# A change to a kernel

A Trainium2 kernel in raw Bass. Each change is traced through the code before it is run; then its result is given, and at the end why.

## The inputs

From the reference program:

~~~python
D_MODEL = 1024
BATCH = 1
SEQ = 512
DEPTH = 2
N_A_LAYERS = DEPTH // 2
N_B_LAYERS = DEPTH - N_A_LAYERS
SSM_GROUP = 16
SSM_GROUPS = D_MODEL // SSM_GROUP
SSM_STATE = 64
SSM_CHUNK = 128
DT_MIN = 1e-3
DT_MAX = 1e-1
HEAD_DIM = 64
N_HEADS = D_MODEL // HEAD_DIM
N_KV_HEADS = N_HEADS // 4
GQA_GROUP = N_HEADS // N_KV_HEADS
WINDOW = 128
ATTN_BLOCK = 128
ROPE_THETA = 500000.0
ROT_DIM = HEAD_DIM // 4
D_FF = 4 * D_MODEL
PLE_DIM = 256
RMS_EPS = 1e-6
NEG_INF = -1e30
RET_HEADS = 8
RET_DK = 64
RET_DV = 128
RET_CHUNK = 128
CONV_W = 1024
CONV_K = 3
MLA_HEADS = 8
MLA_NOPE = 128
MLA_ROPE = 64
MLA_DV = 128
Q_LORA = 384
KV_LORA = 256
ROPE_BASE = 10000.0
EPS = 1e-6
N_EVEN = (DEPTH + 1) // 2
N_ODD = DEPTH // 2
RET_QK = RET_HEADS * RET_DK
RET_V = RET_HEADS * RET_DV
EVEN_SPLITS = (RET_QK, RET_QK, RET_V, RET_V, CONV_W, CONV_W, CONV_W, CONV_W)
EVEN_IN = sum(EVEN_SPLITS)
EVEN_MIX = RET_V + CONV_W
MLA_QK = MLA_NOPE + MLA_ROPE
MLA_V = MLA_HEADS * MLA_DV
def setup_inputs(seed=0):
    out = dict(first_inputs(seed))
    for name, value in second_inputs(seed + 1).items():
        if name != "x":
            out[name + "_2"] = value
    return out
def setup_inputs(seed=0):
    import zlib
    import numpy as np
    out = dict(_drawn_inputs(seed))
    spreads = {}
    factors = {'norm_mix': 3.442,
     'ssm_lambda_re': 8.0,
     'kv_norm': 5.161,
     'attn_sinks': 3.323,
     'norm_ple': 8.0,
     'post_norm_2': 2.852,
     'even_conv_b_2': 8.0,
     'ret_gn_2': 5.016,
     'q_a_norm_2': 8.0,
     'kv_a_norm_2': 4.708}
    for name, (base, spread) in spreads.items():
        noise = np.random.default_rng([zlib.crc32(name.encode()), seed]).standard_normal(out[name].shape)
        drawn = base * np.exp(spread * noise) if base else spread * noise
        out[name] = __import__('jax').numpy.asarray(drawn.astype(out[name].dtype))
    for name, factor in factors.items():
        out[name] = (out[name] * factor).astype(out[name].dtype)
    return out
~~~

## The kernel

This version passes the check below. Parts that the changes do not touch are left out, as marked.

~~~python
from contextlib import ExitStack
import numpy as np
import concourse.bass as bass
from concourse import mybir
F32 = mybir.dt.float32
FR = mybir.dt.float32r
I32 = mybir.dt.int32
ALU = mybir.AluOpType
ACT = mybir.ActivationFunctionType
AX_X = mybir.AxisListType.X
P = 128
TOK = 512
# ... lines 13 to 27 left out
HD, NKV, GQA, WIN = 64, 4, 4, 128
NB = TOK // P
# ... lines 30 to 38 left out
PHASES = [
# ... lines 40 to 43 left out
    ("gate1", 8, 1), ("even", 56, 1), ("eout", 16, 1), ("odd", 6, 1), ("qb", 6, 2), ("kvb", 4, 4), ("mgate", 8, 1), ("oout", 8, 1),
]
N_OUT = {"eout": 8}
S0, SEG0, OUT0, NSTR, SEGS = {}, {}, {}, {}, {}
_s = _g = _o = 0
for _name, _n, _k in PHASES:
    S0[_name], SEG0[_name], OUT0[_name], NSTR[_name], SEGS[_name] = _s, _g, _o, _n, _k
# ... lines 51 to 62 left out
for _name, _n in [("ident", P), ("perm1", P), ("perm2", P), ("ones", P), ("half", 1),
                  ("eps", 1), ("halfpi", 1), ("sgn", 1), ("nsgn", 1), ("turn", 1), ("round", 1), ("inv", 1), ("gam", 4), ("zeta", RH), ("chunk", NC)]:
# ... lines 65 to 82 left out
        self.eng, self.sem, self.n, self.at = eng, sem, 0, None
# ... lines 84 to 94 left out
def program(nc, a):
    with ExitStack() as top:
        def sem(name):
            return top.enter_context(nc.semaphore(name))
# ... lines 99 to 153 left out
        cols = area(main, "cols", [P, 64])
# ... lines 155 to 188 left out
            part = area(st2, "part", [P, 2, TOK])
        with ExitStack() as st:
            qn = area(st, "qn", [P, MH, TOK])
            kn = area(st, "kn", [P, MH, TOK])
            qr = area(st, "qr", [P, 4, TOK])
            krz = area(st, "krz", [P, 2, TOK])
            kr = krz[:, 0, :]
            v3 = area(st, "v3", [P, NB, D])
            cm = area(st, "cm", [P, TOK])
            sm3 = area(st, "sm3", [P, SLOTS, TOK])
            with ExitStack() as st2:
                pair(st2, "L", 5)
            with ExitStack() as st2:
                sg3 = area(st2, "sg3", [P, KT, TOK])
        ytok = v3
        post1 = qr[:, 0:2, :].rearrange("p a b -> p (a b)")
        raw_in = [sem(f"raw_in{r}") for r in range(RING)]
        hi_ready = sem("hi_ready")
        lo_ready = sem("lo_ready")
        seg_done = sem("seg_done")
        evac = sem("evac")
        x_hi = sem("x_hi")
        x_lo = sem("x_lo")
        to_act = sem("to_act")
        to_dve = sem("to_dve")
        ssq_ready = sem("ssq_ready")
        sq_used = sem("sq_used")
        sq_made = sem("sq_made")
        hsq_made = sem("hsq_made")
        nrm_ps = sem("nrm_ps")
        nrm_std = sem("nrm_std")
        last_sq, tok_rc, nrm_bc = sem("last_sq"), sem("tok_rc"), sem("nrm_bc")
        acc_add = sem("acc_add")
        rope_ps = sem("rope_ps")
        part_zero = sem("part_zero")
        rope_done = sem("rope_done")
        rope_cos = sem("rope_cos")
        part_in = [sem("part_in0"), sem("part_in1")]
        vt_ps = sem("vt_ps")
        vt_done = sem("vt_done")
        v_bank, v_scale = sem("v_bank"), sem("v_scale")
        silu_done = sem("silu_done")
        dve_ch, act_ch = sem("dve_ch"), sem("act_ch")
        in_cst, in_lam, in_bc, in_x, in_d = sem("in_cst"), sem("in_lam"), sem("in_bc"), sem("in_x"), sem("in_d")
        in_h, in_pos, in_k = sem("in_h"), sem("in_pos"), sem("in_k")
        in_p = sem("in_p")
        in_pw = [sem("in_pw0"), sem("in_pw1")]
        ple_ps, ple_sb, ple_in = sem("ple_ps"), sem("ple_sb"), sem("ple_in")
# ... lines 237 to 243 stand in the diff
        c_ready = sem("c_ready")
        tn_ready, ang_made, ang_round = sem("tn_ready"), sem("ang_made"), sem("ang_round")
        u_gain, turns, w_ready = sem("u_gain"), sem("turns"), sem("w_ready")
        e_ready, e_used, et_ps, et_sb, v_ps, v_sb, vp, d_ready, z_ready, zp, s_ready = (
            sem(n) for n in ("e_ready", "e_used", "et_ps", "et_sb", "v_ps", "v_sb", "vp", "d_ready", "z_ready", "zp", "s_ready"))
        k_out = sem("k_out")
        t_flat = sem("t_flat")
        kst_ready, t_zero, g_ready, y_ps, yg_ready, yt_ps = (sem(n) for n in ("kst_ready", "t_zero", "g_ready", "y_ps", "yg_ready", "yt_ps"))
        toep = [sem("toep0"), sem("toep1")]
        sc_ps, sc_out, p_ready, pt_ps, pt_ready, o_ps, o_out = (sem(n) for n in ("sc_ps", "sc_out", "p_ready", "pt_ps", "pt_ready", "o_ps", "o_out"))
        rc_ready = sem("rc_ready")
        rk_ps, rs_ps, rk_sb, rs_sb, rkv_ps, rpv, r_ps, r_out = (
            sem(n) for n in ("rk_ps", "rs_ps", "rk_sb", "rs_sb", "rkv_ps", "rpv", "r_ps", "r_out"))
        def C(name):
            return cst[:, CC[name]]
        def gain(name, m):
            return gp[:, GC[name].start + m:GC[name].start + m + 1]
        eps = C("eps")
        M8, TN = 20, 21
        U1 = 8 * 2 * 2
        SUMS = 4
        PAIRS = U1 // 2
        U3 = MH * NB
        MSCALE = float(MN + MR) ** -0.5
        LAT_K = {"qb": 3, "kvb": 2}
        PT = 2 * KT
        PT_AT = (0, 1, 2, 4, 6, 8, 11, 14, PT)
        ple_park = nc.dram_tensor("ple_park", (2, KT, P, TOK), F32, kind="Internal").ap()
        squares = (sq, cy)
        def over(x, axis, n):
            x = x.unsqueeze(axis)
            shape = list(x.shape)
            shape[axis] = n
            return x.to_broadcast(shape)
        def by_group(x):
            return x.rearrange("p (g h) -> p g h", h=GH)
        def matrices(eng, ch, out, tr, pw, pi, first, x, z, gs, op):
            def pws(p):
                return over(p[:, first:first + ST, gs].rearrange("p r g -> p g r"), 3, GH)
            def mat(x):
                return over(x[:, gs, :], 2, ST)
            def cols4(x):
                return x.rearrange("p (g r h) -> p g r h", r=ST, h=GH)
            eng.tensor_tensor(cols4(out), pws(pw), mat(x), ALU.mult)
            last = eng.tensor_tensor(cols4(tr), pws(pi), mat(z), ALU.mult)
            if op is None:
                return last
            ch.link(last)
            return eng.tensor_tensor(out, out, tr, op)
        def toeplitz(eng, half, lags):
            eng.wait_ge(kst_ready, half + 1)
            eng.wait_ge(t_zero, 1)
            for t in lags:
                eng.dma_start(T[GH * (ST - 1 - t):P, half, GH * t:GH * (t + 1), :], kst[0:GH * (t + 1), half, :, :]).then_inc(toep[half], 16)
# ... lines 298 to 308 left out
        def token_block(half, n):
            return h[:, 4 * half:4 * half + 4, n * P:(n + 1) * P], ytok[:, n, half * TOK:(half + 1) * TOK].rearrange("p (m f) -> p m f", f=P)
        def by_token(x):
            return x.rearrange("p (c t) -> p c t", t=ST)
        def stats(un, k):
            return cols[:, 8 * (un % SLOTS1) + 2 * k:8 * (un % SLOTS1) + 2 * k + 2]
        def pair_stats(pair, k):
            s0 = 2 * pair % SLOTS1
            return cols[:, 8 * s0:8 * (s0 + 2)].rearrange("p (s k) -> p s k", s=2)[:, :, 2 * k:2 * k + 2]
        MX, NG, SUM, RC = range(4)
        finpre, eps2 = cols[:, 0:KT], cols[:, KT:KT + 1]
        tok_std, tok_rstd = cols[:, 48:48 + NB], cols[:, 48 + NB:48 + 2 * NB]
        acc2 = cu[:, 2:]
        v_rstd = cols[:, 56:56 + NB]
        tok_sum, tok_bias = (cols[:, 32:32 + NB], cols[:, 36:36 + NB]), cols[:, 40:40 + NB]
# ... lines 324 to 326 left out
        def _(sp):
# ... lines 328 to 384 left out
            def swaps_behind(t):
# ... lines 386 to 388 left out
                elif 1 < t - S0["q"] < KT:
                    m = t - S0["q"]
                    swap(2 + m, q1[:, m, :], 8, OUT0["q"] + m + 1)
                elif 0 <= t - S0["even"] < KT:
                    m = t - S0["even"]
                    swap(10 + m, (q2 if m < 4 else k2)[:, m % 4, :], 32, OUT0["even"] + m + 1)
                elif t == S0["even"] + KT + 3:
# ... lines 396 to 403 left out
            def ple_back(layer, first, seg):
                sp.wait_ge(seg_done, seg)
# ... lines 406 to 419 left out
            ple_back(0, P0, SEG0["glu"] + 16)
# ... lines 421 to 425 left out
                for r in range(RING):
                    next_strip(i, r)
            ple_back(1, P1, SEG0["wo"] + 8)
            with sp.Fori(P1 + 2, E0) as i:
                for r in range(RING):
                    next_strip(i, r)
            single_strips(E0, E1)
            with sp.Fori(E1, NS // RING) as i:
                for r in range(RING):
                    next_strip(i, r)
            for n in range(NB):
                sp.wait_ge(fin, n + 1)
                sp.dma_start(a["out"][n, :, TOK:D], ytok[:, n, TOK:D]).then_inc(out_sem, 16)
                sp.wait_ge(fin_low, n + 1)
                sp.dma_start(a["out"][n, :, 0:TOK], ytok[:, n, 0:TOK]).then_inc(out_sem, 16)
            sp.wait_ge(out_sem, 16 * 2 * NB)
        @block.gpsimd
        def _(pool):
            def clear(first, last):
                for lag in range(first, last):
                    done = nc.gpsimd.memset(T[:, lag // ST, GH * (lag % ST):GH * (lag % ST + 1), :], 0.0)
                return done
            clear(0, 5)
            pool.wait_ge(ang, 1)
            clear(5, 9)
            pool.wait_ge(e_ready, 1)
            clear(9, 2 * ST).then_inc(t_zero, 1)
            def low_strip(i, r):
                pool.wait_ge(hi_ready, RING * i + r + 1)
                for part in range(4):
                    cc = slice(part * D // 4, (part + 1) * D // 4)
                    last = nc.gpsimd.tensor_tensor(wlo[:, r, cc], raw[:, r, cc], whi[:, r, cc].bitcast(F32), ALU.subtract)
                last.then_inc(lo_ready, 1)
            pool.wait_ge(g_ready, NSL)
            low_strip(0, 0)
            low_strip(0, 1)
            pool.wait_ge(y_ps, 7)
            for r in range(2, RING):
                low_strip(0, r)
            I2, R2 = divmod(S0["q"] + 2, RING)
            with pool.Fori(1, I2) as i:
                for r in range(RING):
                    low_strip(i, r)
            for r in range(RING):
                if r == R2:
                    pool.wait_ge(rope_cos, 3)
                low_strip(I2, r)
            with pool.Fori(I2 + 1, NS // RING) as i:
# ... lines 474 to 482 stand in the diff
            got = [0]
            nrm = [0]
            xs = [0]
            def split_strip(t, seg, slot=None, turn=None):
                if slot is None:
                    slot, turn = t % RING, t // RING + 1
                act.wait_ge(raw_in[slot], 16 * turn)
                if not isinstance(seg, int) or seg > 0:
                    act.wait_ge(seg_done, seg)
                nc.scalar.activation(whi[:, slot, :], raw[:, slot, :], ACT.Copy).then_inc(hi_ready, 1)
            def ahead(name, l):
                t = S0[name] + l + LEAD
                if t < NS:
                    split_strip(t, SEG0[name] + SEGS[name] * l)
            def ahead_loop(name, i, j):
                t = S0[name] + j + LEAD
                split_strip(None, SEG0[name] + SEGS[name] * j + SEGS[name] * RING * i, t % RING, t // RING + 1 + i)
            def answer(ins):
                ins.then_inc(to_dve, 1)
            def asked():
                got[0] += 1
                act.wait_ge(to_act, got[0])
            def high(dst, m, src, scale=None):
                if scale is None:
                    nc.scalar.activation(X[dst][0][:, m, :], src, ACT.Copy).then_inc(x_hi, 1)
                else:
                    nc.scalar.activation(X[dst][0][:, m, :], src, ACT.Copy, scale=scale).then_inc(x_hi, 1)
                xs[0] += 1
            def root(n, bias=eps):
                nrm[0] += 1
                act.wait_ge(nrm_ps, nrm[0])
                nc.scalar.activation(std[:, :], ps[:, NRM, :], ACT.Sqrt, bias=bias, scale=1.0 / n).then_inc(nrm_std, 1)
            act.wait_ge(in_lam, 16)
            nc.scalar.activation(tab[:, 0, :], lam[:, 2, :], ACT.Exp).then_inc(tabs, 1)
            act.wait_ge(ang, 1)
            act.wait_ge(in_cst, 32)
            nc.scalar.activation(tab[:, 5, :], tab[:, 1, :], ACT.Exp)
            nc.scalar.activation(tab[:, 6, :], tab[:, 4, :], ACT.Sin)
            ch.link(nc.scalar.activation(tab[:, 7, :], tab[:, 4, :], ACT.Abs))
            nc.scalar.activation(tab[:, 8, :], tab[:, 7, :], ACT.Sin, bias=C("halfpi"), scale=-1.0).then_inc(tabs, 1)
            act.wait_ge(in_x, 16)
            nc.scalar.activation(S[:, :, :], u[:, :, :], ACT.Square).then_inc(sq_x, 1)
            act.wait_ge(sq_x, 1)
            act.wait_ge(in_d, 32)
            def gains(sl):
                for g in range(sl * SG, (sl + 1) * SG):
                    last = nc.scalar.activation(u[:, g, :], u[:, g, :], ACT.Copy, scale=gch[:, g:g + 1])
                last.then_inc(u_gain, 1)
            def angles(q, first, end):
                act.wait_ge(tn_ready, 1)
                for g in range(q * GQ + first, q * GQ + end):
                    last = nc.scalar.activation(Wc[:, g, :], C("chunk"), ACT.Copy, scale=tab[:, TN, g:g + 1])
# ... lines 535 to 545 left out
            def rotations(q):
                gs = slice(q * GQ, (q + 1) * GQ)
                act.wait_ge(turns, q + 1)
                nc.scalar.activation(Wsn[:, gs, :], Wc[:, gs, :], ACT.Sin, scale=C("turn"))
# ... lines 550 to 552 left out
                nc.scalar.activation(Wc[:, gs, :], Wc[:, gs, :], ACT.Sin, bias=C("halfpi"), scale=-2 * PI_IN).then_inc(w_ready, 1)
            def transposed(sl):
                for half in range(2):
                    act.wait_ge(et_ps, 2 * sl + half + 1)
                    nc.scalar.copy(ET[:, 4 * half:4 * half + 4, :], ps[:, 2 + half, :].rearrange("p (g n) -> p g n", g=4)).then_inc(et_sb, 1)
# ... lines 558 to 578 left out
            nc.scalar.activation(ssum[:, 1, :], ssum[:, 0, :], ACT.Sqrt, bias=eps, scale=1.0 / D).then_inc(std_x, 1)
# ... lines 580 to 626 left out
            def gelu(half):
                pair, b = half // 2, half % 2
                act.wait_ge(y_ps, half + 1)
                if pair >= 2:
                    act.wait_ge(yt_ps, pair - 1)
                nc.scalar.activation(yt[:, pair % 2, :, 4 * b:4 * b + 4, :], ps[:, half, :].rearrange("p (g t h) -> p t g h", g=4, t=ST),
                                     ACT.Gelu_apprx_tanh).then_inc(yg_ready, 1)
            def feature_highs(pair):
                act.wait_ge(yt_ps, pair + 1)
                nc.scalar.activation(X["B"][0][:, 2 * pair:2 * pair + 2, :].rearrange("p m (c t) -> p m c t", t=ST), features(pair), ACT.Copy).then_inc(x_hi, 2)
# ... lines 637 to 658 left out
            nc.scalar.activation(rsin[:, :], rsin[:, :], ACT.Sin, scale=C("half"))
            answer(nc.scalar.activation(rcos[:, :], rcos[:, :], ACT.Sin, bias=C("halfpi"), scale=-1.0))
            for m in range(KT):
# ... lines 662 to 665 left out
                act.wait_ge(seg_done, SEG0["glu"] + 2 * m + 1)
# ... lines 667 to 670 left out
            def mlp(layer):
                root(D)
                for kind, c in (("up", 0), ("up", 1), ("down", 0), ("up", 2), ("down", 1), ("up", 3), ("down", 2), ("down", 3)):
# ... lines 674 to 683 left out
                    elif c < CHUNKS - 1:
# ... lines 685 to 693 left out
            def gate(layer):
                ahead(f"gate{layer}", 0)
                root(D)
                for m in range(KT):
# ... lines 698 to 707 left out
                    else:
                        high("C", m, h[:, m, :], finpre[:, m:m + 1])
                        answer(nc.scalar.activation(cy[:, :], h[:, m, :], ACT.Square, scale=gain("fin", m)))
                if layer == 1:
                    act.wait_ge(seg_done, SEG0["even"])
# ... lines 713 to 716 left out
            act.wait_ge(seg_done, SEG0["kv"])
# ... lines 718 to 730 left out
            def exp1(pair):
                asked()
                for un in (2 * pair, 2 * pair + 1):
                    for n in range(2):
                        last = nc.scalar.activation(sm1[:, un % SLOTS1, n, :], sm1[:, un % SLOTS1, n, :], ACT.Exp, bias=stats(un, NG)[:, n:n + 1],
                                                    scale=float(HD) ** -0.5, accum_out=stats(un, SUM)[:, n:n + 1])
                answer(last)
            def norm1(pair):
                un = 2 * pair
                act.wait_ge(rc_ready, pair + 1)
                for n in range(2):
                    last = nc.scalar.activation(sm1[:, un % SLOTS1, n, 0:256], sm1[:, un % SLOTS1, n, 0:256], ACT.Copy, scale=stats(un, RC)[:, n:n + 1])
# ... lines 743 to 773 left out
            nc.scalar.activation(sq[:, :], ps[:, SX, :], ACT.Sqrt, bias=eps, scale=1.0 / D).then_inc(nrm_std, 1)
            for l in range(2, 8):
                ahead("even", l)
            def values(name, half, dst, turn, seg):
                if half == 0:
                    act.wait_ge(evac, OUT0[name] + 8)
                    act.wait_ge(v_scale, turn + 1)
                for n in range(NB):
                    if n < NB - 1:
                        act.wait_ge(v_bank, (NB - 1) * (2 * turn + half) + n + 1)
                    else:
                        act.wait_ge(seg_done, seg)
                    nc.scalar.activation(dst[:, n, half * TOK:(half + 1) * TOK], ps[:, (OUT0[name] + 8 + NB * half + n) % RING, :], ACT.Copy,
                                         scale=v_rstd[:, n:n + 1]).then_inc(evac, 1)
            for l in range(8):
                ahead("even", 8 + l)
                if l % 4 == 3:
                    values("even", l // 4, v2, 0, SEG0["even"] + 8 + l + 1)
# ... lines 792 to 798 left out
            for t in range(8):
# ... lines 800 to 809 left out
                answer(nc.scalar.activation(cy[:, :], cu[:, 0:TOK], ACT.Identity, bias=gain("cb", t), scale=gain("cw", t)))
# ... lines 811 to 818 left out
            act.wait_ge(seg_done, SEG0["eout"])
# ... lines 820 to 829 left out
            act.wait_ge(seg_done, SEG0["eout"] + 2 * KT)
# ... lines 831 to 833 left out
            nc.scalar.activation(tok_std, ps[:, SZ, 0:NB], ACT.Sqrt, bias=eps, scale=1.0 / D).then_inc(nrm_std, 1)
            act.dma_start(cm[:, :], a["cm"]).then_inc(in_cm, 16)
            ahead("odd", 0)
            for m in range(KT):
                asked()
                high("A", m, h[:, m, :], gain("pre1", m))
                if m >= 2:
                    act.wait_ge(sq_used, m - 1)
                nc.scalar.activation(squares[m % 2][:, :], h[:, m, :], ACT.Square).then_inc(sq_made, 1)
            root(D)
            O0 = OUT0["odd"]
            for m in range(5):
                ahead("odd", 1 + m)
                act.wait_ge(evac, O0 + 1 + m + 1)
                high("L", m, kn[:, m, :], gain("qa", m) if m < 3 else gain("kva", m - 3))
                answer(nc.scalar.activation(ev[:, 0, :] if m == 4 else sq[:, :], kn[:, m, :], ACT.Square))
                if m == 3:
                    root(QL)
            for l in range(NSTR["qb"]):
                ahead("qb", l)
            root(KL)
            for l in range(NSTR["kvb"]):
                ahead("kvb", l)
                if l >= 2:
                    values("kvb", l - 2, v3, 1, SEG0["kvb"] + 4 * (l + 1))
            def exp3(un):
                n, q0 = (un % NB + 1) * P, 8 * (un % SLOTS)
                asked()
                answer(nc.scalar.activation(sm3[:, un % SLOTS, 0:n], sm3[:, un % SLOTS, 0:n], ACT.Exp, bias=cols[:, q0 + 1:q0 + 2],
                                            scale=MSCALE, accum_out=cols[:, q0 + 2:q0 + 3]))
            def gates(m):
                act.wait_ge(evac, OUT0["mgate"] + m + 1)
                nc.scalar.activation(sg3[:, m, :], sg3[:, m, :], ACT.Silu).then_inc(silu_done, 1)
            exp3(0)
            exp3(1)
            for un in range(U3):
                n = (un % NB + 1) * P
                if un + 2 < U3:
                    exp3(un + 2)
                act.wait_ge(pt_ps, U1 + un + 1)
                nc.scalar.copy(ev[:, un % 2, 0:n], ps[:, 2 + un % 2, 0:n]).then_inc(pt_ready, 1)
                if un % NB == 0 and un:
                    gates(un // NB - 1)
                if un % NB == 1 and un > NB:
                    act.wait_ge(o_out, un // NB)
                    high("C", un // NB - 1, sg[:, :])
                if un % NB == 2:
                    ahead("mgate", un // NB)
            act.wait_ge(sc_ps, PAIRS + U3)
            act.dma_start(post1, a["post1"].partition_broadcast(P)).then_inc(in_post, 16)
# ... lines 884 to 892 stand in the diff
                    continue
                half = l // 4
                for n in range(NB):
                    if n < NB - 1:
                        act.wait_ge(v_bank, (NB - 1) * (4 + half) + n + 1)
                    else:
                        act.wait_ge(seg_done, SEG0["oout"] + l + 1)
                    nc.scalar.activation(sm3[:, n, :], ps[:, (OUT0["oout"] + NB * half + n) % RING, :], ACT.Square,
                                         accum_out=tok_sum[half][:, n:n + 1]).then_inc(tok_sq, 1)
                    if half:
# ... lines 903 to 911 stand in the diff
            nrm = [0]
            def product(slot, k, bank, xh, xl, first, last):
                w = slice(k * P, (k + 1) * P)
                out = ps[:, bank, :]
                nc.tensor.matmul(out, whi[:, slot, w], xh, start=first, stop=False)
                nc.tensor.matmul(out, whi[:, slot, w], xl, start=False, stop=False)
                return nc.tensor.matmul(out, wlo[:, slot, w], xh, start=False, stop=last)
            def short_strip(name, l, per, k_tiles, x, xt, x0=0, banks=None, low=x_lo):
                slot = (S0[name] + l) % RING
                pe.wait_ge(lo_ready, S0[name] + l + 1)
                for q in range(per):
                    o = OUT0[name] + per * l + q
                    bank = o % RING if banks is None else banks[q]
                    if o >= RING:
                        pe.wait_ge(evac, o - RING + 1)
                    for k in range(k_tiles):
                        pe.wait_ge(low, xt + x0 + k + 1)
                        last = product(slot, q * k_tiles + k, bank, X[x][0][:, x0 + k, :], X[x][1][:, x0 + k, :], k == 0, k == k_tiles - 1)
                    last.then_inc(seg_done, 1)
            pe.wait_ge(in_d, 32)
            pe.wait_ge(in_cst, 32)
            def transpose_inputs(sl):
                pe.wait_ge(e_ready, sl + 1)
                for half in range(2):
                    if sl:
                        pe.wait_ge(et_sb, 2 * sl - 1 + half)
                    for g in range(4):
                        last = nc.tensor.transpose(ps[:, 2 + half, g * P:(g + 1) * P], E[:, sl % 2, 4 * half + g, :], C("ident"))
                    last.then_inc(et_ps, 1)
            def kernel_products(sl, first, end):
                for g in range(first, end):
                    gg = sl * SG + g
                    last = nc.tensor.matmul(ps[:, gg // 32, gg % 32 * GH:(gg % 32 + 1) * GH], E[:, sl % 2, g, :], bC[:, 0, gg * GH:(gg + 1) * GH],
                                            start=True, stop=True)
                if end == SG:
                    last.then_inc(e_used, 1)
            def ple_product(i):
                layer, m = 1 - i // KT, i % KT
                pe.wait_ge(in_p, 32)
                pe.wait_ge(in_pw[layer], 32)
                if i == 0:
                    pe.wait_ge(ss_x, 1)
                if i >= 3:
                    pe.wait_ge(ple_sb, i - 2)
                weights = (raw[:, m // 4, :], late_w[m // 4])[layer]
                for k in range(2):
                    w = m % 4 * 2 + k
                    last = nc.tensor.matmul(ps[:, PLE_BANK[i % 3], :], weights[:, w * P:(w + 1) * P], raw[:, 2 + layer, k * TOK:(k + 1) * TOK],
                                            start=(k == 0), stop=(k == 1))
# ... lines 961 to 1027 left out
            def glu_part(l, first, end):
# ... lines 1029 to 1034 left out
                if end == KT:
                    last.then_inc(seg_done, 1)
# ... lines 1037 to 1042 left out
            def strip(name, l, j, x, xt, step=1, each=None):
# ... lines 1044 to 1052 left out
                last.then_inc(seg_done, 1)
            def first_strips(name, n, x, xt, step=1, each=None):
                pe.wait_ge(lo_ready, S0[name] + n)
                pe.wait_ge(evac, OUT0[name] + n - RING)
                for k in range(KT):
                    pe.wait_ge(x_lo, xt + step * k + 1)
                    for l in range(n):
                        last = product((S0[name] + l) % RING, k, (OUT0[name] + l) % RING, X[x][0][:, k, :], X[x][1][:, k, :], k == 0, k == KT - 1)
                        if k == KT - 1:
                            last.then_inc(seg_done, 1)
                    if each is not None:
                        each(k)
            def strip_part(name, l, part, x, bank=NRM, ahead=0):
# ... lines 1066 to 1071 left out
                if part == 3:
                    last.then_inc(seg_done, 1)
# ... lines 1074 to 1077 left out
            def odd_strips():
                pe.wait_ge(lo_ready, S0["odd"] + 2)
                pe.wait_ge(evac, OUT0["odd"] + 2 - RING)
                for k in range(KT):
# ... lines 1082 to 1089 left out
                    for slot, out in at:
                        last = nc.tensor.matmul(out, whi[:, slot, w], xl, start=False, stop=(k == KT - 1))
                        if k == KT - 1:
                            last.then_inc(seg_done, 1)
# ... lines 1094 to 1115 left out
            def token_norm():
# ... lines 1117 to 1126 left out
                for j in range(NB):
                    last = nc.tensor.matmul(ps[:, SY, j * P:(j + 1) * P], tok_rstd[:, j:j + 1].to_broadcast([P, P]), C("ident"), start=True, stop=True)
# ... lines 1129 to 1156 left out
            def query_half(m, half, part):
                strip_part("q", m, 2 * half + part, "C", QB[m % 2], 1)
# ... lines 1159 to 1188 left out
            def out_part(l, k):
# ... lines 1190 to 1196 left out
                if k == KT - 1:
                    last.then_inc(seg_done, 1)
# ... lines 1199 to 1208 left out
            for pair in range(PAIRS):
                m, half = 2 + (pair + 1) // 2, (pair + 1) % 2
                if pair % 2 == 1 and pair + 2 < PAIRS:
                    scores1(pair + 2)
                if m < KT:
                    query_half(m, half, 0)
# ... lines 1215 to 1228 left out
                if m < KT:
                    query_half(m, half, 1)
# ... lines 1231 to 1249 left out
            def value_strip(name, l, half, x, x0, tiles, first, last, o0=8, xt=None):
                slot = (S0[name] + l) % RING
                pe.wait_ge(lo_ready, S0[name] + l + 1)
                for n in range(NB):
                    o = OUT0[name] + o0 + NB * half + n
                    if xt is not None and half == 0:
# ... lines 1256 to 1265 left out
                    if n == NB - 1:
                        done.then_inc(seg_done, SEGS[name])
                    elif last:
                        done.then_inc(v_bank, 1)
# ... lines 1270 to 1307 left out
            for l in range(32):
# ... lines 1309 to 1312 left out
                elif l % 8 == 2:
                    ret_keys_values(jp)
                elif l % 8 == 3:
                    ret_out(jp, 0)
                elif l % 8 == 4:
                    norm(sq[:, :])
                    ret_out(jp, 1)
                elif l % 8 == 5:
                    norm(sq[:, :])
            with pe.Fori(0, 2) as i:
                for j in range(8):
# ... lines 1324 to 1332 left out
                    last.then_inc(seg_done, 1)
# ... lines 1334 to 1391 left out
            for l in range(8):
                value_strip("oout", l, l // 4, "C", l % 4 * 2, 2, l % 4 == 0, l % 4 == 3, 0, XT["oo"])
        @block.vector
        def _(dve):
# ... lines 1396 to 1408 left out
            def reduce_angle(x, k):
                ch.link(V.tensor_scalar(k, x, 1.0 / TWO_PI, ROUND, ALU.mult, ALU.add))
                ch.link(V.tensor_scalar(k, k, ROUND, None, ALU.subtract))
                for part in (PI_A, PI_B, PI_C):
                    ch.link(V.scalar_tensor_tensor(x, k, -part, x, ALU.mult, ALU.add))
# ... lines 1414 to 1421 left out
            V.tensor_tensor(den, t1, t2, ALU.add)
# ... lines 1423 to 1426 left out
            ch.link(V.tensor_tensor(cr, t1, t2, ALU.add))
# ... lines 1428 to 1433 left out
            ch.link(V.tensor_scalar(t1, th, ST / TWO_PI, ROUND, ALU.mult, ALU.add))
            V.scalar_tensor_tensor(tn, t1, ROUND, tn, ALU.subtract, ALU.subtract).then_inc(tn_ready, 1)
            def cmul(o_r, o_i, a_r, a_i, b_r, b_i, s1, s2):
# ... lines 1437 to 1441 left out
                ch.link(V.tensor_tensor(o_i, s1, s2, ALU.add))
# ... lines 1443 to 1468 left out
            def scan(sl):
# ... lines 1470 to 1475 left out
                ch.link(V.tensor_tensor(z1[:, :], z1[:, :], z2[:, :], ALU.add))
                dve.wait_ge(d_ready, sl + 1)
                V.tensor_tensor_scan(z2[:, :], dec[:, :, :].rearrange("p g c -> p (g c)"), z1[:, :], 0.0, ALU.mult, ALU.add).then_inc(z_ready, 1)
# ... lines 1479 to 1486 left out
            def inputs(sl):
# ... lines 1488 to 1493 left out
                matrices(V, ch, E[:, sl % 2, :, :].rearrange("p g n -> p (g n)"), bt[:, :], pEr, sEi, 0, b1, b2, gs, ALU.add).then_inc(e_ready, 1)
            def outputs(sl):
# ... lines 1496 to 1504 left out
                elif sl >= 4:
# ... lines 1506 to 1509 left out
                matrices(V, ch, out_place(sl).rearrange("p g n -> p (g n)"), second_place(sl).rearrange("p g n -> p (g n)"), pwr, pwi, 1,
                         by_group(bC[:, 0, :]), by_group(bC[:, 1, :]), gs, None if sl < 2 * SUMS else ALU.add).then_inc(g_ready, 1)
# ... lines 1512 to 1517 left out
            V.tensor_reduce(ssum[:, 0, :], ps[:, NRM, :].rearrange("p (g c) -> p c g", c=NC), AX_X, ALU.add).then_inc(ss_x, 1)
# ... lines 1519 to 1527 left out
            def kernel_diagonal(b):
                dve.wait_ge(in_k, 16)
                dve.wait_ge(k_out, b + 1)
                V.tensor_tensor(kst[0:GH, b, :, :], kst[0:GH, b, :, :], skip[:, b, :, :], ALU.add).then_inc(kst_ready, 1)
# ... lines 1532 to 1554 left out
            def out_ready(name, o, ends=1):
                dve.wait_ge(seg_done, SEG0[name] + ends * (o + 1))
# ... lines 1557 to 1570 left out
            def add_square(last):
                dve.wait_ge(acc_add, adds[0])
                V.tensor_tensor(acc[:, :], acc[:, :], sq[:, :], ALU.add).then_inc(ssq_ready if last else acc_add, 1)
# ... lines 1574 to 1581 left out
            def rotate(n, src, dst, cos, sin, s1, s2):
# ... lines 1583 to 1585 left out
                V.tensor_tensor(dst, s1, s2, ALU.add).then_inc(rope_done, 1)
            def rotate_first(n, src, dst, part_bank, cos, sin, s1):
# ... lines 1588 to 1590 left out
                V.tensor_tensor(dst, part_bank, s1, ALU.add).then_inc(rope_done, 1)
            def rotate_by(n, src, dst, part_bank, cos, sin, s1, s2):
# ... lines 1593 to 1595 left out
                V.tensor_tensor(dst, s1, s2, ALU.add).then_inc(rope_done, 1)
# ... lines 1597 to 1615 left out
            for m in range(KT + 1):
# ... lines 1617 to 1626 left out
                if m < KT:
                    dve.wait_ge(evac, OUT0["glu"] + 2 * m + 2)
                    ask(V.tensor_tensor(h[:, m, :], h[:, m, :], ev[:, 0, :], ALU.add))
                    dve.wait_ge(to_act, asks[0])
            def mlp(layer):
                root()
                for kind, c in (("up", 0), ("up", 1), ("down", 0), ("up", 2), ("down", 1), ("up", 3), ("down", 2), ("down", 3)):
                    name = f"{kind}{layer}_{c}"
                    if kind == "up":
                        x = X[HIDDEN[layer][c % 2]]
                        with dve.Fori(0, 8 // RING) as i:
                            for j in range(RING):
                                o = RING * i + j
                                dve.wait_ge(seg_done, SEG0[name] + o + 1)
# ... lines 1641 to 1644 left out
                    elif c < CHUNKS - 1:
                        with dve.Fori(0, 8 // RING) as i:
                            for j in range(RING):
                                o = RING * i + j
                                dve.wait_ge(seg_done, SEG0[name] + o + 1)
                                V.tensor_tensor(h[:, o, :], bank(name, j), h[:, o, :], ALU.add).then_inc(evac, 1)
                    else:
                        dve.wait_ge(evac, OUT0[name])
                        start_sum()
                        for m in range(KT):
                            out_ready(name, m)
                            V.tensor_tensor(h[:, m, :], bank(name, m), h[:, m, :], ALU.add).then_inc(evac, 1)
# ... lines 1657 to 1660 left out
            def gate(layer):
# ... lines 1662 to 1669 left out
                def finish(m):
# ... lines 1671 to 1674 left out
                    else:
                        low("C", m, h[:, m, :], finpre[:, m:m + 1])
                        answered()
                        ch.link(V.tensor_tensor(acc2, acc2, cy[:, :], ALU.add))
                for m in range(KT + 1):
# ... lines 1680 to 1683 left out
                    if m < KT:
# ... lines 1685 to 1687 left out
                        ask(V.tensor_tensor(h[:, m, :], h[:, m, :], ev[:, 1, :], ALU.add))
# ... lines 1689 to 1695 left out
            dve.wait_ge(seg_done, SEG0["kv"])
# ... lines 1697 to 1707 left out
            def masked_max(pair):
# ... lines 1709 to 1712 left out
                V.tensor_tensor(sm1[:, s0:s0 + 2, :, 0:256], ps[:, 0:2, :].rearrange("p b (n k) -> p b n k", n=2), over(msk, 1, 2), ALU.add).then_inc(sc_out, 1)
# ... lines 1714 to 1751 left out
            for m in range(KT):
                out_ready("wo", m)
                V.tensor_tensor(h[:, m, :], bank("wo", m) if m >= 2 else ps[:, QB[m], :], h[:, m, :], ALU.add).then_inc(evac, 1)
# ... lines 1755 to 1761 left out
            for m in range(KT):
                dve.wait_ge(hsq_made, m + 1)
                ch.link(V.tensor_tensor(acc[:, :], acc[:, :], hsq[:, m, :], ALU.add))
            V.scalar_tensor_tensor(acc2, acc[:, :], EPS, acc2, ALU.mult, ALU.add).then_inc(ssq_ready, 2)
# ... lines 1766 to 1773 left out
            def token_columns(x, sums):
                ch.link(V.tensor_tensor(sums.rearrange("p (n k) -> p n k", n=NB), x.rearrange("p (n k) -> p n k", n=NB), over(C("ident"), 1, NB), ALU.mult))
                V.tensor_reduce(v_rstd, sums.rearrange("p (n k) -> p n k", n=NB), AX_X, ALU.add).then_inc(v_scale, 1)
# ... lines 1777 to 1816 left out
            def states(jp):
# ... lines 1818 to 1820 left out
                for n in range(2, NB):
                    last = V.scalar_tensor_tensor(acc[:, n * P:(n + 1) * P], acc[:, (n - 1) * P:n * P], gam,
                                                  ps[:, SX, (n - 1) * P:n * P], ALU.mult, ALU.add)
# ... lines 1824 to 1833 left out
            for k in range(8):
# ... lines 1835 to 1846 left out
                ch.link(V.scalar_tensor_tensor(cy[:, :], cu[:, 1:TOK + 1], gain("cw", 8 + k), cy[:, :], ALU.mult, ALU.add))
                ch.link(V.scalar_tensor_tensor(cy[:, :], cu[:, 2:TOK + 2], gain("cw", 16 + k), cy[:, :], ALU.mult, ALU.add))
# ... lines 1849 to 1875 left out
            V.reciprocal(tok_rstd, tok_std).then_inc(tok_rc, 1)
# ... lines 1877 to 1883 left out
            for m in range(KT):
                ask(V.tensor_tensor(h[:, m, :], h[:, m, :], ev[:, m % 2, :], ALU.add))
# ... lines 1886 to 1892 left out
            for m in range(5):
# ... lines 1894 to 1900 left out
                if m == 1:
# ... lines 1902 to 1904 left out
                    for b in range(2):
                        r, z = slice(64 * b, 64 * b + 64), slice(64 - 64 * b, 128 - 64 * b)
                        V.memset(krz[z, b, :], 0.0)
                        last = V.tensor_tensor(krz[r, b, :], ev[r, 0, :], ev[r, 1, :], ALU.add)
                    last.then_inc(rope_done, 1)
            V.tensor_tensor(acc[:, :], sq[:, :], ev[:, 0, :], ALU.add).then_inc(ssq_ready, 1)
            dve.wait_ge(rope_done, 19)
            for o in range(12):
                scaled("qb", o, qn[:, o, :] if o < 8 else qr[:, o - 8, :], by=sg)
            root(sq)
            dve.wait_ge(x_lo, xs[0])
            for l in range(NSTR["kvb"]):
                for o in range(4 * l, min(4 * l + 4, 8)):
                    scaled("kvb", o, kn[:, o, :], by=sq)
                if l == 0:
                    token_columns(sq[:, :], ev[:, 0, :])
                    dve.wait_ge(v_scale, 2)
                rotate_by(4 + l, qr[:, l, :], qr[:, l, :], ps[:, SX + l % 2, :], rcos[:, :], rsin[:, :], ev[:, 0, :], ev[:, 1, :])
                dve.wait_ge(rope_done, 20 + l)
            dve.wait_ge(evac, OUT0["mgate"])
            dve.wait_ge(in_cm, 16)
            def masked_max3(un):
                n, q0 = (un % NB + 1) * P, 8 * (un % SLOTS)
                dve.wait_ge(sc_ps, PAIRS + un + 1)
                V.tensor_tensor(sm3[:, un % SLOTS, 0:n], ps[:, un % 2, 0:n], cm[:, TOK - n:TOK], ALU.add).then_inc(sc_out, 1)
                dve.wait_ge(sc_out, PAIRS + un + 1)
                ch.link(V.tensor_reduce(cols[:, q0:q0 + 1], sm3[:, un % SLOTS, 0:n], AX_X, ALU.max))
                ask(V.tensor_scalar(cols[:, q0 + 1:q0 + 2], cols[:, q0:q0 + 1], -MSCALE, None, ALU.mult))
            def normed3(un):
                n, q0 = (un % NB + 1) * P, 8 * (un % SLOTS)
                answered()
                ch.link(V.reciprocal(cols[:, q0 + 3:q0 + 4], cols[:, q0 + 2:q0 + 3]))
                V.tensor_scalar(sm3[:, un % SLOTS, 0:n], sm3[:, un % SLOTS, 0:n], cols[:, q0 + 3:q0 + 4], None, ALU.mult).then_inc(p_ready, 1)
            def gated(hh):
                dve.wait_ge(o_ps, KT + hh + 1)
                dve.wait_ge(silu_done, 8 + hh + 1)
                V.tensor_tensor(sg[:, :], ps[:, SX + hh % 2, :], sg3[:, hh, :], ALU.mult).then_inc(o_out, 1)
            masked_max3(0)
            masked_max3(1)
            for un in range(U3):
                if un + 2 < U3:
                    if un + 2 >= SLOTS:
                        dve.wait_ge(pt_ps, U1 + un + 3 - SLOTS)
                    masked_max3(un + 2)
                normed3(un)
                if un % NB == 1 and un > NB:
                    gated(un // NB - 1)
                if un % NB == 2 and un > NB:
                    low("C", un // NB - 1, sg[:, :])
                if un % NB == NB - 1:
                    dve.wait_ge(h_ps, un // NB + 1)
                    V.tensor_copy(h[:, un // NB, :], ps[:, SZ, :]).then_inc(h_sb, 1)
                    scaled("mgate", un // NB, sg3[:, un // NB, :], at=NRM)
            gated(MH - 1)
            dve.wait_ge(o_out, MH)
# ... lines 1960 to 1966 stand in the diff
            V.tensor_scalar(tok_bias, tok_sum[0], 1.0 / D, EPS, ALU.mult, ALU.add).then_inc(tok_eps, 1)
            for n in range(NB):
                token_output(1, n)
                dve.wait_ge(tok_root, n + 1)
                V.reciprocal(tok_rstd[:, n:n + 1], tok_std[:, n:n + 1]).then_inc(tok_inv, 1)
                dve.wait_ge(tok_inv, n + 1)
                dve.wait_ge(evac, OUT0["oout"] + NB + n + 1)
                x, y = token_block(1, n)
                V.scalar_tensor_tensor(y, y, tok_rstd[:, n:n + 1], x, ALU.mult, ALU.add).then_inc(fin, 1)
            assert xs[0] == XT["oo"] + 8
        return nc
def constants():
    f = np.float32
    cst = np.zeros((P, NCC), f)
    cst[:, CC["ident"]] = np.eye(P)
    cst[:, CC["ones"]] = 1.0
    m1, m2 = (np.zeros((P, P), f) for _ in range(2))
    for m, n in ((m1, 8), (m2, 32)):
        for b in (0, 64):
            for d in range(n):
                m[b + d + n, b + d], m[b + d, b + d + n] = 1.0, 1.0
    cst[:, CC["perm1"]], cst[:, CC["perm2"]] = m1, m2
    cst[:, CC["half"]] = np.where(np.arange(P) % 64 < 32, -1.0, 1.0)[:, None]
    cst[:, CC["eps"]] = EPS
    cst[:, CC["halfpi"]] = np.pi / 2
    cst[:, CC["sgn"]] = np.where(np.arange(P) < 64, 1.0, -1.0)[:, None]
    cst[:, CC["nsgn"]] = -cst[:, CC["sgn"]]
    cst[:, CC["turn"]] = 2 * PI_IN * cst[:, CC["sgn"]]
    cst[:, CC["round"]] = ROUND
    cst[:, CC["chunk"]] = np.arange(NC)[None, :]
    inv = (f(10000.0) ** (-np.arange(0, MR, 2, dtype=f) / f(MR))).astype(f)
    cst[:, CC["inv"]] = inv[np.arange(P) % 32][:, None]
    lg = np.log1p(-np.exp2(-5.0 - np.arange(RH)))
    k = np.arange(P)
    cst[:, CC["zeta"]] = np.exp(lg[None, :] * (P - 1.0 - k[:, None])) * RDK ** -0.5
    for j in range(4):
        cst[:, CC["gam"].start + j] = np.exp(lg[2 * j + (k >= 64)] * P)
    rel = k[None, :] - k[:, None]
    rmask = np.where(rel[:, None, :] >= 0, np.exp(lg[None, :, None] * np.maximum(rel, 0)[:, None, :]), 0.0) * RDK ** -0.5
    xi = np.stack([np.exp(lg[2 * j + (k >= 64)][:, None] * (k[None, :] + 1.0)) for j in range(4)], 1)
    inv1 = (f(500000.0) ** (-np.arange(0, 16, 2, dtype=f) / f(16))).astype(f)
    ang = (np.arange(TOK, dtype=f)[None, :] * inv1[:, None]).astype(f)
    rope1 = np.zeros((P, 2, TOK), f)
    rope1[:, 0] = 1.0
    for b in (0, 64):
        for q in (0, 8):
            rope1[b + q:b + q + 8, 0], rope1[b + q:b + q + 8, 1] = np.cos(ang), (1.0 if q else -1.0) * np.sin(ang)
    kj, qi = np.arange(256)[None, :], k[:, None] + P
    band = (kj <= qi) & (qi - kj < WIN)
# ... lines 2016 to 2029 left out
def layouts(v):
# ... lines 2031 to 2057 left out
    w["oout"] = value_strips(v["odd_w_out_2"][0], 2)
    def cols(x):
# ... lines 2060 to 2064 left out
    gpack = np.concatenate([cols(g[n]) if n != "sink" else np.broadcast_to(v["attn_sinks"][0][heads][None, :], (P, 16)) for n in GC], 1)
# ... lines 2066 to 2098 left out
~~~

## The check

Each version is built for the chip and then run in the instruction-level simulator with its race detector on. The run must end, and the outputs must be finite and agree with the reference within bounds. A version can fail by a data race, a semaphore race, a deadlock, NaN or inf, wrong values, a read of memory that it has not written, or a refusal by the build. The simulator fills memory that was never written with NaN and refuses most reads of bytes that still belong to an earlier tile.

## Change 1, to the kernel above

~~~diff
--- before.py
+++ after.py
@@ -237,7 +237,7 @@
         ple_out = [sem(f"ple_out{b}") for b in range(3)]
         in_a1, in_rt, in_cm = sem("in_a1"), sem("in_rt"), sem("in_cm")
         fin, out_sem = sem("fin"), sem("out_sem")
-        fin_low, y_scaled, in_post = sem("fin_low"), sem("y_scaled"), sem("in_post")
+        fin_low, in_post = sem("fin_low"), sem("in_post")
         tok_sq, tok_eps, tok_root, tok_inv = sem("tok_sq"), sem("tok_eps"), sem("tok_root"), sem("tok_inv")
         h_ps, h_sb = sem("h_ps"), sem("h_sb")
         tabs, ang, sq_x, ss_x, ss_ps, std_x, u_ready = (sem(n) for n in ("tabs", "ang", "sq_x", "ss_x", "ss_ps", "std_x", "u_ready"))
@@ -474,9 +474,9 @@
                 for r in range(RING):
                     low_strip(i, r)
             for n in range(NB):
-                pool.wait_ge(y_scaled, n + 1)
+                pool.wait_ge(tok_inv, n + 1)
                 x, y = token_block(0, n)
-                nc.gpsimd.tensor_tensor(y, x, y, ALU.add).then_inc(fin_low, 1)
+                nc.gpsimd.scalar_tensor_tensor(y, y, tok_rstd[:, n:n + 1], x, ALU.mult, ALU.add).then_inc(fin_low, 1)
         @block.scalar
         def _(act):
             ch = Chain(act, act_ch)
@@ -884,9 +884,7 @@
             gates(MH - 1)
             act.wait_ge(o_out, MH)
             high("C", MH - 1, sg[:, :])
-            def scaled_half(n):
-                act.wait_ge(tok_inv, n + 1)
-                nc.scalar.activation(ytok[:, n, 0:TOK], ytok[:, n, 0:TOK], ACT.Copy, scale=tok_rstd[:, n:n + 1]).then_inc(y_scaled, 1)
+            nc.scalar.activation(cols[:, 44:45], eps, ACT.Sqrt)
             for l in range(8):
                 ahead("oout", l)
                 if l % 4 < 3:
@@ -903,9 +901,6 @@
                         act.wait_ge(tok_eps, 1)
                         act.wait_ge(tok_sq, NB + n + 1)
                         nc.scalar.activation(tok_std[:, n:n + 1], tok_sum[1][:, n:n + 1], ACT.Sqrt, bias=tok_bias[:, n:n + 1], scale=1.0 / D).then_inc(tok_root, 1)
-                        if n:
-                            scaled_half(n - 1)
-            scaled_half(NB - 1)
             assert xs[0] == XT["oo"] + 8
         @block.tensor
         def _(pe):
@@ -1960,7 +1955,12 @@
             low("C", MH - 1, sg[:, :])
             dve.wait_ge(in_post, 16)
             def token_output(half, n):
-                dve.wait_ge(tok_sq, NB * half + n + 1)
+                if half == 0:
+                    dve.wait_ge(tok_sq, n + 1)
+                elif n < NB - 1:
+                    dve.wait_ge(v_bank, (NB - 1) * 5 + n + 1)
+                else:
+                    dve.wait_ge(seg_done, SEG0["oout"] + 8)
                 V.tensor_tensor(ytok[:, n, half * TOK:(half + 1) * TOK], bank("oout", NB * half + n), post1[:, half * TOK:(half + 1) * TOK], ALU.mult).then_inc(evac, 1)
             for n in range(NB):
                 token_output(0, n)
~~~

### Trace

1. The diff, hunk by hunk.
 - Semaphores: `y_scaled` is no longer created; `fin_low` and `in_post` stay.
 - Pool tail: waits `tok_inv` instead of `y_scaled`. The add becomes `scalar_tensor_tensor` over `ytok[:, n, 0:TOK]`, `tok_rstd[:, n:n+1]` and `h`.
 - ScalarE: `scaled_half` is removed, and one `Sqrt` of `eps` into `cols[:, 44:45]` is added.
 - ScalarE loop: both calls of `scaled_half` are removed.
 - VectorE `token_output`: half 0 keeps `tok_sq`; half 1 waits on `v_bank`, or on `seg_done` for n = 3. It touches the PSUM banks of "oout".

2. The first question is whether any `y_scaled` use is left. Its wait on Pool and its increment in `scaled_half` are both gone, and no other printed line names it. In the printed text the removal is complete.

3. Pool's new wait. `tok_inv` is raised once per n by `V.reciprocal(tok_rstd[:, n:n + 1], ...)`, so for n = 0..3 it reads 1..4 and Pool waits for 1..4. The only incrementer is VectorE, in order. VectorE and Pool only wait for thresholds and nothing clears the semaphore. The value read, `tok_rstd[:, n]`, carries its increment on its own producer, so that read is ordered.

4. Pool also reads `ytok[:, n, 0:TOK]`, written by `token_output(0, n)`, whose increment goes to `evac`. Does `tok_inv` cover it? Take n = 0. PE's half-1 output n = 0 needs the ring bank back, which is an `evac` condition. Only then do `v_bank` 16, ScalarE's Square, `tok_root` 1 and the reciprocal follow. For n = 3 the half-0 write precedes on the same VectorE queue all of `token_output(1, 0..3)` and the reciprocal, and the bank-return chain runs through it too, if the ring comes round by then. PE's `evac` wait in `value_strip` is in left-out lines. VectorE is a strict FIFO, several instructions lie between, and the reciprocal itself waits on `tok_root` from ScalarE. No printed line opens a gap here.

5. The other operand is `x`, the `h` block 0..3 for columns of n. It was written by VectorE's `h_sb` copies in the head loop, before `gated(MH - 1)`, and is far upstream of `tok_inv`. Half 1 of `h` is blocks 4..7, and VectorE's own `fin` instruction writes only `ytok[:, n, TOK:D]`. Pool writes `ytok[:, n, 0:TOK]`. The areas are disjoint, and SP waits `fin_low` for the low half.

6. Operand legality on Pool: `ytok` is `v3`, an SBUF area, `h` is SBUF, and the scalar is a [P, 1] column of `cols`. No operand is in PSUM, which Pool could not touch. Whether the builder takes `scalar_tensor_tensor` on Pool is not settled by printed lines, and the Trainium skill does not say. VectorE's form with the same operand shapes is used at the end of its own loop. This remains a small open risk.

7. Values: the old result was `y * rstd + x` in two instructions, and the new one is `(y mult rstd) add x`. The operand order `(in0, scalar, in1, op0, op1)` matches VectorE's `V.scalar_tensor_tensor(y, y, tok_rstd[...], x, ALU.mult, ALU.add)`. The arithmetic agrees.

8. The dummy `Sqrt` writes column 44. Live columns in this tail are 32..35 and 36..39 (`tok_sum`), 40..43 (`tok_bias`), 48..51 and 52..55. The attention columns are `q0 .. q0+3` with q0 a multiple of 8, so 40..43 at most near here. Column 44 is nobody's in this tail. `eps` is a constant column loaded at the start. ScalarE writes no other column it later reads through 44. Nothing reads the result.

9. Half-1 thresholds in `token_output`. `v_bank` gains 3 per half: even gives 3 and 6, kvb 9 and 12, and oout half 0 gives 15. So half 1 has 16, 17 and 18 for n = 0, 1, 2. The new wait is `(NB - 1) * 5 + n + 1` = 16, 17, 18, and ScalarE waits `(NB - 1) * (4 + half) + n + 1` = 16, 17, 18. For n = 3, `SEG0["oout"] + 8` equals ScalarE's `SEG0["oout"] + l + 1` at l = 7. Matmul data is therefore complete before VectorE reads.

10. Could an early `evac` free a bank before ScalarE's Square has read it? `evac` from half 1 lies at `OUT0["oout"] + 5 .. + 8`. After half 1 PE has no further output: the loop over l ends at 7. No writer follows, so there is no overwrite. For half 0 the wait on `tok_sq` n + 1 remains, which protects both the bank and the `tok_sum[0]` read by `tok_bias`.

11. What did the removed half-1 wait on `tok_sq` do besides that? ScalarE runs `nc.scalar.activation(sm3[:, n, :], ps[:, (OUT0["oout"] + NB * half + n) % RING, :], ACT.Square, ...)` and then increments `tok_sq`. VectorE reads `bank("oout", NB * half + n)`, the same bank, all 128 partitions and 512 columns. Before, `tok_sq` NB + n + 1 placed VectorE's read after ScalarE's. Now, with n = 0, both engines wait for exactly `v_bank` 16 and both may start. ScalarE's Square follows immediately on its wait. VectorE has finished `tok_bias` and waits at the same threshold.

12. Is any later line ordering the two? `dve.wait_ge(tok_root, n + 1)` comes after the multiply. ScalarE's half-1 Square waits on nothing from VectorE beyond `tok_eps`, which comes after the Square. For n = 1, VectorE waits 17 after `tok_root` 1, and ScalarE also goes to 17. For n = 3 both wait on the same `seg_done` value. So every half-1 pair is unordered on one bank, in all four quadrants.

13. Both accesses are reads, so contents are not disputed. The Trainium skill's PSUM page, however, counts a ScalarE read with a VectorE read of one bank and quadrant as a collision, with wrong data returned, and asks for a guard by bank × quadrant. With 512 elements per partition the two streams overlap for hundreds of nanoseconds. That is a bank conflict under the check's race class, if its detector counts reads against reads.

14. Deadlock: VectorE needs `tok_root`, ScalarE needs `tok_eps` and `tok_sq` (its own), Pool needs `tok_inv`. ScalarE no longer waits on `tok_inv`, and VectorE raises `tok_eps` before its first wait on `tok_root`, so there is no cycle.

15. Weighing: counts, values and column 44 hold. The two weak points are the unordered ScalarE and VectorE reads of each half-1 oout bank, met at n = 0, and Pool's new instruction. The first is nearly certain to overlap; only a detector that ignores read pairs would let the version through. The forecast is a PSUM bank conflict.

Verdict before the run: it fails with a data race (chance of passing: 45 in 100).

### Result

The version was refused by the build.

~~~text
ValueError: I-751: Engine Pool is invalid for TensorScalarPtr instruction. Must be DVE. A scalar_tensor_tensor runs only on the Vector engine (DVE), and the compiler refuses the program. Use nc.vector.scalar_tensor_tensor
  line 2095, in kernel: program(nc, a)
  line 442, in program: @block.gpsimd
  line 479, in _: nc.gpsimd.scalar_tensor_tensor(y, y, tok_rstd[:, n:n + 1], x, ALU.mult, ALU.add).then_inc(fin_low, 1)
~~~

## Trying a fix

The build refuses `nc.gpsimd.scalar_tensor_tensor` in the Pool tail: it becomes a TensorScalarPtr instruction, which must run on DVE. Change 1 set this off by replacing Pool's `tensor_tensor` add; step 6 left the point open. Pool needs a form it already builds: a `tensor_tensor` multiply by the broadcast `tok_rstd` column, then the add. The add reads the product, so `y_scaled` returns as Pool's own semaphore between them. VectorE would bring back work the change gave to Pool. No other printed Pool line has the slip. The refusal also hides steps 11 to 13: `token_output` half 1 lets VectorE and ScalarE read one PSUM bank unordered, a collision by the Trainium skill's PSUM page. Those wait lines are a fault themselves, so the `tok_sq` wait returns.

~~~diff
--- before.py
+++ after.py
@@ -238,5 +238,5 @@
         in_a1, in_rt, in_cm = sem("in_a1"), sem("in_rt"), sem("in_cm")
         fin, out_sem = sem("fin"), sem("out_sem")
-        fin_low, in_post = sem("fin_low"), sem("in_post")
+        fin_low, y_scaled, in_post = sem("fin_low"), sem("y_scaled"), sem("in_post")
         tok_sq, tok_eps, tok_root, tok_inv = sem("tok_sq"), sem("tok_eps"), sem("tok_root"), sem("tok_inv")
         h_ps, h_sb = sem("h_ps"), sem("h_sb")
@@ -477,5 +477,8 @@
                 pool.wait_ge(tok_inv, n + 1)
                 x, y = token_block(0, n)
-                nc.gpsimd.scalar_tensor_tensor(y, y, tok_rstd[:, n:n + 1], x, ALU.mult, ALU.add).then_inc(fin_low, 1)
+                low = ytok[:, n, 0:TOK]
+                nc.gpsimd.tensor_tensor(low, low, tok_rstd[:, n:n + 1].to_broadcast([P, TOK]), ALU.mult).then_inc(y_scaled, 1)
+                pool.wait_ge(y_scaled, n + 1)
+                nc.gpsimd.tensor_tensor(y, x, y, ALU.add).then_inc(fin_low, 1)
         @block.scalar
         def _(act):
@@ -1956,10 +1959,5 @@
             dve.wait_ge(in_post, 16)
             def token_output(half, n):
-                if half == 0:
-                    dve.wait_ge(tok_sq, n + 1)
-                elif n < NB - 1:
-                    dve.wait_ge(v_bank, (NB - 1) * 5 + n + 1)
-                else:
-                    dve.wait_ge(seg_done, SEG0["oout"] + 8)
+                dve.wait_ge(tok_sq, NB * half + n + 1)
                 V.tensor_tensor(ytok[:, n, half * TOK:(half + 1) * TOK], bank("oout", NB * half + n), post1[:, half * TOK:(half + 1) * TOK], ALU.mult).then_inc(evac, 1)
             for n in range(NB):
~~~

Pool now issues only `tensor_tensor`, which it already runs in `low_strip`. `tok_inv` orders its reads of the column and of `ytok`, and `y_scaled` reaches n + 1 before the add, so `fin_low` still marks the finished row. The restored `tok_sq` wait cannot close a cycle, since the Square needs nothing from that multiply. The new risks are Pool's broadcast operand and the extra `Sqrt` on column 44; both look small beside the closed faults. Chance of passing: 87 in 100.

The patched version passed the check.

The pass confirms that Pool builds the broadcast `tensor_tensor`, with `y_scaled` ordering its two steps, so the patch cures the refusal; it was not run on a chip. No run tested the `tok_sq` hunk alone, and it gives up the half-1 overlap. One reason is false: VectorE would not "bring back work", since `scaled_half` had scaled on ScalarE and Pool had added. The sentence "Pool now issues only `tensor_tensor`" holds for the tail alone, since `clear` still issues `memset`.

## Why change 1 failed

A `scalar_tensor_tensor` is accepted only on the Vector engine, whatever its operand shapes or waits. The rule comes from the build's message, and the stop falls while `program` traces the Pool block, before any simulation. Before the change, this loop of Pool only added with `tensor_tensor`, and ScalarE's `scaled_half` did the scaling, so the rule was never met.

On a chip. The build refuses this version, so no program exists and nothing reaches a chip.

The trace in hindsight. Step 6 reached the deciding line and left it open: "Whether the builder takes `scalar_tensor_tensor` on Pool is not settled by printed lines". Step 15 then ranked it behind the bank conflict, although a refusal by the build is met before any race. Its clause "only a detector that ignores read pairs would let the version through" is false, since no detector sees a version that the build refuses. The printed code gave a warning: every printed `scalar_tensor_tensor` is a `V.` call, and the printed Pool computations are `memset` and `tensor_tensor`. That is evidence, not proof; the rule itself must be known.

Step 4 closed on "No printed line opens a gap". The completion wait it named for the half-0 multiply is PE's `evac` wait, and that line of `value_strip` and the size of `RING` are left out; the order does not rest on them, since VectorE issues that multiply before the reciprocal whose increment `tok_inv` counts. The patched version rests on the same order, since Pool's multiply touches that half of `ytok` after a wait on `tok_inv` alone, and it passed. The bound "40..43 at most" in step 8 rests on `SLOTS`, which is also left out; the `q0` columns miss 44 in any case, because q0 is a multiple of 8 and they end at `q0+3`.

The bank finding of steps 11 to 13 is sound as reading: the half-1 `Square` and VectorE multiply read one bank unordered, and the PSUM page counts read pairs. Whether the checker would report it was not tested. The patched version does not have it, since `dve.wait_ge(tok_sq, NB * half + n + 1)` is back.

To carry over. When a change moves a computation to another engine or fuses it there, check first that the builder accepts that instruction on that engine: `scalar_tensor_tensor` is accepted only on the Vector engine. Settle a possible refusal before weighing any race, because the build comes before the simulation.
